# A change to a kernel

A Trainium2 kernel in raw Bass. Each change is traced through the code before it is run; then its result is given, and at the end why.

## The inputs

From the reference program:

~~~python
D_MODEL = 2048
BATCH = 1
SEQ = 256
DEPTH = 1
N_MIXERS = 3
EPS = 1e-6
PLE_DIM = 256
D_FF = -(-8 * D_MODEL // (3 * 256)) * 256
SB_HEAD_DIM = 128
SB_HEADS = D_MODEL // SB_HEAD_DIM
Q_BLOCK = 128
S5_GROUP = 16
S5_GROUPS = D_MODEL // S5_GROUP
S5_STATE = 64
S5_CHUNK = 128
ML_HEADS = 8
ML_QK_DIM = D_MODEL // ML_HEADS // 2
ML_V_DIM = D_MODEL // ML_HEADS
ML_NQK = ML_HEADS * ML_QK_DIM
ML_IN = 2 * ML_NQK + 2 * D_MODEL + 2 * ML_HEADS
ML_CHUNK = 128
N_SB = (DEPTH + 2) // N_MIXERS
N_S5 = (DEPTH + 1) // N_MIXERS
N_ML = DEPTH // N_MIXERS
kernel_name = "hybrid_sb_s5_mlstm_trunk"
_drawn_inputs = setup_inputs
def setup_inputs(seed: int = 0) -> dict:
    key = jax.random.key(seed)
    ks = iter(jax.random.split(key, 40))
    def nrm(shape, scale):
        return jax.random.normal(next(ks), shape, jnp.float32) * scale
    D = D_MODEL
    G, P, GS = S5_GROUPS, S5_STATE, S5_GROUP
    n_idx = jnp.arange(P, dtype=jnp.float32)
    f_bias = jnp.linspace(3.0, 6.0, ML_HEADS, dtype=jnp.float32)
    return {
        "x": nrm((BATCH, SEQ, D), 1.0),
        "p": nrm((DEPTH, BATCH, SEQ, PLE_DIM), 1.0),
        "norm_mix": 1.0 + nrm((DEPTH, D), 0.02),
        "norm_ffn": 1.0 + nrm((DEPTH, D), 0.02),
        "sb_w_in": nrm((N_SB, D, 3 * D), D ** -0.5),
        "sb_q_gain": 1.0 + nrm((N_SB, SB_HEAD_DIM), 0.02),
        "sb_k_gain": 1.0 + nrm((N_SB, SB_HEAD_DIM), 0.02),
        "sb_w_out": nrm((N_SB, D, D), D ** -0.5),
        "s5_w_in": nrm((N_S5, D, D), D ** -0.5),
        "s5_lam_re": -0.5 * jnp.exp(nrm((N_S5, G, P), 0.05)),
        "s5_lam_im": math.pi * n_idx + nrm((N_S5, G, P), 0.05),
        "s5_log_dt": jax.random.uniform(next(ks), (N_S5, G), jnp.float32, math.log(1e-3), math.log(1e-1)),
        "s5_b_re": nrm((N_S5, G, P, GS), (2 * GS) ** -0.5),
        "s5_b_im": nrm((N_S5, G, P, GS), (2 * GS) ** -0.5),
        "s5_c_re": nrm((N_S5, G, GS, P), (2 * P) ** -0.5),
        "s5_c_im": nrm((N_S5, G, GS, P), (2 * P) ** -0.5),
        "s5_d": nrm((N_S5, G, GS), 1.0),
        "s5_w_glu": nrm((N_S5, D, D), D ** -0.5),
        "s5_w_out": nrm((N_S5, D, D), D ** -0.5),
        "ml_w_in": nrm((N_ML, D, ML_IN), D ** -0.5),
        "ml_gate_bias": jnp.concatenate([jnp.zeros((ML_HEADS,), jnp.float32), f_bias])[None, :] + nrm((N_ML, 2 * ML_HEADS), 0.1),
        "ml_head_gain": 1.0 + nrm((N_ML, ML_HEADS, ML_V_DIM), 0.02),
        "ml_w_out": nrm((N_ML, D, D), D ** -0.5),
        "ffn_w_gate": nrm((DEPTH, D, D_FF), D ** -0.5),
        "ffn_w_up": nrm((DEPTH, D, D_FF), D ** -0.5),
        "ffn_w_down": nrm((DEPTH, D_FF, D), D_FF ** -0.5),
        "ple_norm": 1.0 + nrm((DEPTH, D), 0.02),
        "ple_w_gate": nrm((DEPTH, D, D), D ** -0.5),
        "ple_w_proj": nrm((DEPTH, PLE_DIM, D), PLE_DIM ** -0.5),
    }
def setup_inputs(seed=0):
    import zlib
    import numpy as np
    out = dict(_drawn_inputs(seed))
    spreads = {}
    factors = {'norm_mix': 4.145, 'norm_ffn': 4.869, 'sb_q_gain': 8.0, 'sb_k_gain': 8.0, 'ple_norm': 8.0}
    for name, (base, spread) in spreads.items():
        noise = np.random.default_rng([zlib.crc32(name.encode()), seed]).standard_normal(out[name].shape)
        drawn = base * np.exp(spread * noise) if base else spread * noise
        out[name] = __import__('jax').numpy.asarray(drawn.astype(out[name].dtype))
    for name, factor in factors.items():
        out[name] = (out[name] * factor).astype(out[name].dtype)
    return out
~~~

## The kernel

This version passes the check below. Parts that the changes do not touch are left out, as marked.

~~~python
import itertools
from contextlib import ExitStack
import numpy as np
import concourse.bass as bass
from concourse import mybir
F32 = mybir.dt.float32
F32R = mybir.dt.float32r
ACT = mybir.ActivationFunctionType
ALU = mybir.AluOpType
AX_X = mybir.AxisListType.X
P = 128
NT = 512
# ... lines 13 to 15 left out
RING = 4
EPS = 1e-6
ROW = 512
def trunk(nc, x_in, p_in, g_mix, g_ffn, w_in, g_q, g_k, w_o, w_gate, w_up, w_down, g_ple, w_pg, w_pp, out):
    _, SEQ, D = x_in.shape
    TB = SEQ // P
    KD = D // P
    FF = w_gate.shape[1]
    KF = FF // P
    KP = w_pp.shape[0] // P
    HD = g_q.shape[1]
    HEADS = D // HD
    HG = NT // HD
    GROUPS = HEADS // HG
    XN = D // NT
    FN = FF // NT
    CB = NT // P
    assert TB == 2 and HD == P and D % NT == 0 and FF % NT == 0 and KP == 2 and KD == 16 and HG == 4
    D_UNITS = [[2 * i, 2 * i + 1] for i in range(KD // 2)]
    F_UNITS = [[2 * i, 2 * i + 1] for i in range(KF // 2)]
    G_UNITS = D_UNITS
    DU, FU, EU = len(D_UNITS), len(F_UNITS), len(G_UNITS) + 1
    AU = 3 * DU
    CU = 2 * DU
# ... lines 40 to 42 left out
    B_END = [B_HEAD.index((t, D_UNITS[7])) for t in range(BT)]
    assert all(n % RING == 0 for n in (AU, CU, XN * FU, XN * EU, BH, DU))
    A0 = 0
# ... lines 46 to 61 stand in the diff
    E_TURN, E_UNITS = 2, 4
    E_HI, E_LO = E_TURN + E_UNITS, E_TURN + E_UNITS + 1
    B_LEFT = [(0, B_P0 + 1), (1, B_P1 + 1), (2, 1), (1, B_P1 + 2)]
    A_HEAD = [(0, 0), (1, 0), (0, 1), (1, 1)] + [(0, k) for k in range(2, DU)] + [(1, k) for k in range(2, DU)] + [(2, k) for k in range(DU)]
    X_AT = [A_HEAD.index((0, k)) for k in range(DU)]
    Q_END = A_HEAD.index((0, DU - 1))
# ... lines 68 to 74 stand in the diff
    assert sorted(C_HEAD) == [(part, k) for part in range(2) for k in range(DU)]
    A_EVERY = 3
# ... lines 77 to 80 left out
    K_NORM, K_TURN, K_UNITS, K_SPLIT = 20, 20, 4, 0
    Q = 32
# ... lines 83 to 88 stand in the diff
    with ExitStack() as ctx:
        def sb(name, shape, dt=F32, where=ctx):
            return where.enter_context(nc.sbuf_tensor(name, shape, dt, align_bytes=32))
        def row(name, shape, dt=F32, where=ctx):
            return where.enter_context(nc.sbuf_tensor(name, shape, dt, align_bytes=ROW))
        def sem(name):
            return ctx.enter_context(nc.semaphore(name))
        x = row("x", [P, TB, D])
        xT = [row("xT_hi", [P, KD, SEQ], F32R), row("xT_lo", [P, KD, SEQ], F32R)]
        pT = [row("pT_hi", [P, KP, SEQ], F32R), row("pT_lo", [P, KP, SEQ], F32R)]
        raw = row("raw", [P, RING, 2, NT])
        w_parts = [row("w_hi", [P, RING, 2, NT], F32R), row("w_lo", [P, RING, 2, NT], F32R)]
        stage = row("stage", [P, TB, NT])
        ident = row("ident", [P, P])
        junk = sb("junk", [P, NT])
        gains = sb("gains", [P, 3 * KD + 2])
        MIX, FFN, PLE, QG, KG = 0, KD, 2 * KD, 3 * KD, 3 * KD + 1
# ... lines 106 to 109 left out
        rstd = sb("rstd", [P, TB])
        rstd2 = sb("rstd2", [P, TB])
# ... lines 112 to 115 left out
        with ExitStack() as attention:
# ... lines 117 to 137 left out
            k_side = squares[:, :, :].rearrange("p t n -> p (t n)").rearrange("p (h s) -> p h s", h=HG)
            softplus = at("softplus", [P, 3 * P])
# ... lines 140 to 146 stand in the diff
        x_sides = [side[:, :, :].rearrange("p c s -> p (c s)").rearrange("p (t a c i) -> p t a c i", t=TB, a=QN, c=CB),
# ... lines 148 to 153 stand in the diff
        acc.append([R, Z])
# ... lines 155 to 160 stand in the diff
        unit_used = sem("unit_used")
        half_landed = [sem(f"half_landed{u}") for u in range(SPLIT)]
# ... lines 163 to 167 left out
        half_done = sem("half_done")
        acc_free = [[sem(f"acc_free{i}{tb}") for tb in range(TB)] for i in range(3)]
        x_loaded = [sem(f"x_loaded{r}") for r in range(KD // 2)]
        p_loaded = sem("p_loaded")
        p_side_ready = sem("p_side_ready")
        p_hi_ready = sem("p_hi_ready")
        pT_ready = sem("pT_ready")
# ... lines 175 to 188 left out
        k_hi_ready = sem("k_hi_ready")
        kT_ready = sem("kT_ready")
# ... lines 191 to 196 stand in the diff
        side_hi_ready = sem("side_hi_ready")
        side_lo_ready = sem("side_lo_ready")
# ... lines 199 to 222 left out
        sig_ready = sem("sig_ready")
# ... lines 224 to 226 left out
        def left(eng, pair, tiles):
            for tb in range(TB):
                eng.wait_ge(acc_free[pair][tb], tiles)
        def done(tile):
            return tile % 2, tile // 2 + 1
        def slot(u):
            return u % RING
        block = ctx.enter_context(nc.Block())
        @block.sync
# ... lines 236 to 242 stand in the diff
            def store_weights(h, i):
                sp.wait_ge(weight_blocks, h + 1)
                if h >= 2:
                    sp.wait_ge(weight_moved[i % 2], 16 * QN * (h // 2))
                sp.dma_start(w_scratch[i % 2][:, :, :], w_blocks[i % 2][:, :, :, :].rearrange("p b k i -> p b (k i)")
                             ).then_inc(weight_stored[i % 2], 16)
            def fetch_weights(h, i):
                sp.wait_ge(weight_stored[i % 2], 16 * (h // 2 + 1))
# ... lines 251 to 304 left out
            def move_x(step):
                for t in range(XN):
# ... lines 307 to 311 left out
                    if step == B_FETCH[t]:
                        sp.wait_ge(x_stored, 16 * (t + 1))
                        if t > 1:
                            sp.wait_ge(x_side_lo_ready, t - 1)
                        for b in range(QN):
                            sp.dma_start(x_sides[t % 2][b * Q:(b + 1) * Q, :, :, :, :].rearrange("j t a c i -> j t a (c i)"),
                                         x_scratch[t % 2][:, :, b, :].rearrange("(a j) t n -> j t a n", j=Q)).then_inc(x_fetched, 16)
            for u in range(DU):
                load(B2 + u, u, D_UNITS[u], w_o[:, LAST * NT:(LAST + 1) * NT])
                move_x(u)
# ... lines 322 to 334 stand in the diff
                    if k < EU - 1:
                        load(E0 + n * EU + u, n * EU + u, G_UNITS[k], w_pg[:, bass.ts(n, NT)])
                    else:
                        load(E0 + n * EU + u, n * EU + u, list(range(KP)), w_pp[:, bass.ts(n, NT)])
            def store_out(n):
                for tb in range(TB):
                    sp.wait_ge(x_final, n * TB + tb + 1)
# ... lines 342 to 358 left out
        def _(pool):
# ... lines 360 to 418 left out
            for i in range(HG):
# ... lines 420 to 425 stand in the diff
            act.dma_start(mix_rows[:, :], g_mix[0, :].rearrange("(c p) -> c p", p=P)).then_inc(mix_loaded, 16)
# ... lines 427 to 434 stand in the diff
                act.wait_ge(T_ready, r + 1)
                for k in range(2):
                    c = 2 * r + k
                    last = act.activation(xT[0][:, c, :], T[r % 2][:, k, :], ACT.Copy, scale=gains[:, MIX + c:MIX + c + 1])
                last.then_inc(turned_hi, 1)
# ... lines 440 to 459 left out
            def x_side_hi(t):
                act.wait_ge(x_fetched, 16 * QN * (t + 1))
                for i in range(CB):
                    c = t * CB + i
                    last = act.activation(xT[0][:, c, :].rearrange("p (m i) -> p m i", i=Q),
                                          x_sides[t % 2][:, :, :, i, :].rearrange("p t a i -> p (t a) i"), ACT.Copy,
                                          scale=gains[:, FFN + c:FFN + c + 1])
                last.then_inc(x_side_hi_ready, 1)
# ... lines 468 to 474 left out
            def square_tile(t, pair, tiles, done):
                left(act, pair, tiles)
                for tb in range(TB):
                    act.wait_ge(x_ssq_ready, done * TB + tb)
                    act.activation(junk[:, :], x[:, tb, bass.ts(t, NT)], ACT.Square,
                                   accum_out=x_ssq[:, bass.ds(t, 1), tb:tb + 1].rearrange("p a b -> p (a b)")).then_inc(x_ssq_ready, 1)
# ... lines 481 to 565 left out
            def tiles_of_b(step):
                for t in range(XN):
                    if step == B_SQUARE[t]:
                        square_tile(t, *B_LEFT[t], XN + t)
                    if step == B_HI[t]:
                        x_side_hi(t)
            for u in range(DU):
# ... lines 573 to 622 stand in the diff
                        act.wait_ge(half_done, TE + 2 * n + (2 if n == 0 else 1))
                    else:
                        act.wait_ge(unit_used, U + 1)
                    act.activation(stage[:, tb, :], acc[0][tb][:, :], ACT.Sigmoid,
                                   scale=rstd[:, tb:tb + 1]).then_inc(acc_free[0][tb], 1)
            def embed(n, first=False):
                U0 = E0 + n * EU
# ... lines 630 to 642 left out
        def _(dve):
# ... lines 644 to 809 left out
            def add_residual(t, tile, U, pair, sums):
                dve.wait_ge(x_ssq_ready, sums * TB)
                for tb in range(TB):
# ... lines 813 to 816 left out
                    part = x[:, tb, bass.ts(t, NT)]
# ... lines 818 to 824 left out
                attend(u - B_FROM, GROUPS - 1)
            def turn_side(k, i, n, pair, tiles, t=None):
# ... lines 827 to 833 stand in the diff
                    source = stage[a * Q:(a + 1) * Q, :, :] if t is None else x[a * Q:(a + 1) * Q, :, bass.ts(t, NT)]
                    last = dve.transpose(
                        side[b * Q:(b + 1) * Q, :, :].rearrange("p c (t s) -> p t c s", t=TB)[:, :, :, a * Q:(a + 1) * Q],
                        source.rearrange("p t (c s) -> p t c s", s=P)[:, :, :, b * Q:(b + 1) * Q])
                if i == n - 1:
                    last.then_inc(side_ready, 1)
# ... lines 840 to 868 left out
            def tiles_of_b(step):
                for t in range(XN):
                    if step == B_LO[t]:
                        x_side_lo(t)
                    if step == B_ADD[t]:
                        add_residual(t, TBO + t, C0 - 1 if t == LAST else B0 + B_END[t], B_LEFT[t][0], XN)
                    if step == B_BLOCK[t]:
                        block_x(t)
            for u in range(DU):
# ... lines 878 to 896 stand in the diff
            def turn_p(i):
                if i == 0:
                    dve.wait_ge(p_loaded, 16)
                    dve.wait_ge(x_ssq_ready, 2 * XN * TB)
                for a, b in QUADRANTS[i * QN * QN // P_STEPS:(i + 1) * QN * QN // P_STEPS]:
                    last = dve.transpose(
                        p_side[b * Q:(b + 1) * Q, :, :].rearrange("p k (t s) -> p t k s", t=TB)[:, :, :, a * Q:(a + 1) * Q],
                        p_sb[a * Q:(a + 1) * Q, :, :].rearrange("p t (k s) -> p t k s", s=P)[:, :, :, b * Q:(b + 1) * Q])
                if i == P_STEPS - 1:
                    last.then_inc(p_side_ready, 1)
# ... lines 907 to 933 stand in the diff
                    lo(D0 + n * FU + u, n * FU + u, 2)
                    if u == 1:
                        if first:
                            times_up(FN - 1, D0 - 1)
# ... lines 938 to 944 stand in the diff
                        if u == TURN_LO:
                            side_lo(P_TURN + n - 1, n - 1, PLE)
# ... lines 947 to 998 left out
        def _(pe):
# ... lines 1000 to 1115 left out
            for u, (t, blocks) in enumerate(B_HEAD):
# ... lines 1117 to 1122 left out
                products(B0 + u, u, oT, blocks, pair, blocks[0] == 0, blocks[-1] == KD - 1, tiles - 1)
            pair, tiles = B_LEFT[LAST]
# ... lines 1125 to 1145 stand in the diff
            def embed(n, first=False):
                for u in range(EU):
                    U = E0 + n * EU + u
                    k = E_HEAD[u] if first else u
                    if k < EU - 1:
                        if first:
                            pe.wait_ge(side_lo_ready, P_TURN + G_UNITS[k][-1] // CB + 1)
# ... lines 1153 to 1191 left out
def kernel(**inputs):
# ... lines 1193 to 1196 left out
    for name in _INS:
# ... lines 1198 to 1201 left out
        args.append(nc.dram_tensor(f"in_{name}", a.shape, mybir.dt.from_np(a.dtype), kind="ExternalInput").ap())
# ... lines 1203 to 1206 left out
~~~

## The check

Each version is built for the chip and then run in the instruction-level simulator with its race detector on. The run must end, and the outputs must be finite and agree with the reference within bounds. A version can fail by a data race, a semaphore race, a deadlock, NaN or inf, wrong values, a read of memory that it has not written, or a refusal by the build. The simulator fills memory that was never written with NaN and refuses most reads of bytes that still belong to an earlier tile.

## Change 1, to the kernel above

~~~diff
--- before.py
+++ after.py
@@ -46,16 +46,37 @@
     B0 = A0 + GROUPS * AU
     B2 = B0 + BH
     C0 = B2 + (XN - BT) * DU
-    D0 = C0 + FN * CU
+    PAIRS, KH = 3, KD // 2
+    KINDS = "SNNNSNNN"
+    SM, NM = KINDS.count("S"), KINDS.count("N")
+    AT = [4 * KINDS[:i].count("S") + 2 * KINDS[:i].count("N") for i in range(KH + 1)]
+    S_AT, N_AT = [a for a, kind in zip(AT, KINDS) if kind == "S"], [a for a, kind in zip(AT, KINDS) if kind == "N"]
+    MU = AT[KH]
+    MATRICES = 2 * PAIRS
+    AFTER_PAIRS = 2 + 2 * PAIRS
+    BEFORE_PAIRS, FS = 2, 5
+    C2 = C0 + BEFORE_PAIRS * CU
+    C8 = C2 + MATRICES * MU
+    D0 = C8 + (FS - BEFORE_PAIRS) * CU
+    SQ, NQ = MATRICES * SM, MATRICES * NM
+    assert FN == FS + 2 * PAIRS and MU % RING == 0 and NQ % 2 == 0
+    def s_unit(s, i):
+        return C2 + s // SM * MU + S_AT[s % SM] + i
+    def n_unit(n, i):
+        return C2 + n // NM * MU + N_AT[n % NM] + i
+    def standard(j):
+        return (j, C0 + j * CU) if j < BEFORE_PAIRS else (j - 2 * PAIRS, C8 + (j - AFTER_PAIRS) * CU)
+    def loads_before(U):
+        return U if U < C2 else U - (C8 - C2)
     E0 = D0 + XN * FU
     TA, TBO = 0, 3 * GROUPS
     TC = TBO + XN
-    TD = TC + 2 * FN
+    TD = TC + 2 * FS
     TE = TD + XN
     B_P0, B_P1 = 3 * GROUPS // 2, 3 * GROUPS // 2
     C_P0, C_P1 = B_P0 + 1, B_P1 + 2
-    D_P0 = C_P0 + FN
-    E_P0, E_P1 = D_P0 + XN, C_P1 + FN
+    D_P0 = C_P0 + FS
+    E_P0, E_P1 = D_P0 + XN, C_P1 + FS
     X_ROUNDS = KD // 2
     P_FROM, P_STEPS = 11, 4
     E_HEAD = [EU - 1] + list(range(EU - 1))
@@ -68,7 +89,7 @@
     assert sorted(A_HEAD) == [(part, k) for part in range(3) for k in range(DU)] and SPLIT == 3
     LAST = XN - 1
     HALF = NT // 2
-    H_TURN, P_TURN = 0, FN
+    P_TURN = 0
     C_HEAD = [(part, 2 * k + i) for k in range(2) for part in range(2) for i in range(2)]
     C_HEAD += [(part, k) for part in range(2) for k in range(4, 8)]
     GATE_END = C_HEAD.index((0, DU - 1))
@@ -83,6 +104,9 @@
     QN = P // Q
     QUADRANTS = list(itertools.product(range(QN), range(QN)))
     TURN_AT, TURN_UNITS = 2, 5
+    H_BLOCK, H_STORE, H_FETCH, H_HI, H_LO = 1, 6, 8, 8, 9
+    S_FROM, S_HI, S_LO = 2, 11, 12
+    SIG_AT = 5, 7, 9, 15
     TURN_HI, TURN_LO = TURN_AT + TURN_UNITS + 1, TURN_AT + TURN_UNITS + 2
     B_ADD, B_SQUARE, B_BLOCK = (0, 1, 3, 11), (2, 4, 6, 13), (0, 4, 7, 11)
     B_STORE, B_FETCH, B_HI, B_LO = (5, 9, 12, 16), (7, 11, 14, 18), (7, 10, 13, 17), (8, 11, 14, 18)
@@ -140,7 +164,17 @@
             neg_log_1m = at("neg_log_1m", [P, 3 * P])
             behind = at("behind", [P, 3 * P])
             carried = at("carried", [P, 3 * P])
-        hT = [row("hT_hi", [P, KF, SEQ], F32R), row("hT_lo", [P, KF, SEQ], F32R)]
+        HF = 6 * CB
+        hT = [[row("hT_hi0", [P, HF, SEQ], F32R), row("hT_lo0", [P, HF, SEQ], F32R)]]
+        with ExitStack() as pairs:
+            S = [row("tokens_hi", [P, 4, SM, P], F32R, pairs), row("tokens_lo", [P, 4, SM, P], F32R, pairs)]
+            T13, T24 = row("T13", [P, 2, NT], F32, pairs), row("T24", [P, 2, NT], F32, pairs)
+            raw_n = row("raw_n", [P, 2, 2, NT], F32, pairs)
+            spare = row("spare", [P, 4, NT], F32, pairs)
+            stage2, part_a, part_b = spare[:, 0:2, :], spare[:, 2, :], spare[:, 3, :]
+            A32 = raw_n[:, 0, :, :].rearrange("p a n -> p (a n)").rearrange("p (a c s) -> p a c s", a=4, s=P)
+            S32 = spare[:, 0:2, :].rearrange("p a n -> p (a n)").rearrange("p (a c s) -> p a c s", a=4, s=P)
+        hT.append([row("hT_hi1", [P, KF - HF, SEQ], F32R), row("hT_lo1", [P, KF - HF, SEQ], F32R)])
         side = row("side", [P, CB, SEQ])
         p_sb = row("p_sb", [P, TB, KP * P])
         p_side = junk[:, :].rearrange("p (k s) -> p k s", k=KP)
@@ -148,6 +182,14 @@
                    row("x_side", [P, TB, QN, CB, Q])[:, :, :, :, :]]
         x_blocks = stage[:, :, :].rearrange("p t (b n) -> p t b n", b=QN)
         x_scratch = [nc.dram_tensor(f"x_scratch{i}", [P, TB, QN, CB * Q], F32, kind="Internal").ap() for i in range(2)]
+        n_raw = [raw[:, 2, :, :], raw[:, 3, :, :], raw_n[:, 0, :, :], raw_n[:, 1, :, :]]
+        part_1 = p_sb[:, :, :].rearrange("p t n -> p (t n)")
+        h_blocks = side[:, :, :].rearrange("p c s -> p (c s)").rearrange("p (t b n) -> p t b n", t=TB, b=QN)
+        h_side = x_sides[1]
+        h_scratch = x_scratch[0]
+        def hidden_blocks(a, j):
+            c = j * CB
+            return hT[0][a][:, c:c + CB, :] if c < HF else hT[1][a][:, c - HF:c - HF + CB, :]
         acc = [[ctx.enter_context(nc.psum_tensor(f"acc{i}{tb}", [P, NT], F32)) for tb in range(TB)] for i in range(2)]
         Z = ctx.enter_context(nc.psum_tensor("Z", [P, NT], F32))
         R = ctx.enter_context(nc.psum_tensor("R", [P, NT], F32))
@@ -155,6 +197,20 @@
         T = [ctx.enter_context(nc.psum_tensor(f"T{i}", [P, 2, SEQ], F32)) for i in range(2)]
         O = T[1]
         Zs = [Z, T[0][:, :, :].rearrange("p a s -> p (a s)")]
+        P1, P2, P3, P4, P5, P6, P7, P8 = range(8)
+        banks = [Z[:, :], acc[0][0][:, :], acc[1][0][:, :], acc[0][1][:, :], R[:, :]]
+        banks += [t[:, :, :].rearrange("p a s -> p (a s)") for t in T] + [acc[1][1][:, :]]
+        product_read = [sem(f"product_read{i}") for i in range(8)]
+        s_landed = sem("s_landed")
+        n_landed = [sem(f"n_landed{i}") for i in range(4)]
+        differences_ready = sem("differences_ready")
+        tokens_step = sem("tokens_step")
+        tokens_hi_ready = sem("tokens_hi_ready")
+        tokens_ready = sem("tokens_ready")
+        pair_sig_ready = sem("pair_sig_ready")
+        pair_gated = sem("pair_gated")
+        pair_sum_ready = sem("pair_sum_ready")
+        pair_multiplied = sem("pair_multiplied")
         landed = [sem(f"landed{s}") for s in range(RING)]
         hi_ready = sem("hi_ready")
         lo_ready = sem("lo_ready")
@@ -191,6 +247,11 @@
         x_blocks_ready = sem("x_blocks_ready")
         x_stored = sem("x_stored")
         x_fetched = sem("x_fetched")
+        h_blocks_ready = sem("h_blocks_ready")
+        h_stored = sem("h_stored")
+        h_fetched = sem("h_fetched")
+        h_hi_ready = sem("h_hi_ready")
+        h_lo_ready = sem("h_lo_ready")
         x_side_hi_ready = sem("x_side_hi_ready")
         x_side_lo_ready = sem("x_side_lo_ready")
         side_ready = sem("side_ready")
@@ -236,7 +297,7 @@
         def _(sp):
             def load(U, u, blocks, columns):
                 n = len(blocks)
-                if not isinstance(U, int) or U >= RING:
+                if U >= RING:
                     sp.wait_ge(lo_ready, U - RING + 1)
                 src = columns[blocks[0] * P:(blocks[0] + n) * P, :].rearrange("(k p) n -> p k n", p=P)
                 sp.dma_start(raw[:, slot(u), 0:n, :], src).then_inc(landed[slot(u)], 16)
@@ -322,13 +383,81 @@
             for u, (part, k) in enumerate(C_HEAD):
                 load(C0 + u, u, D_UNITS[k], (w_gate, w_up)[part][:, 0:NT])
                 move_x(DU + u)
-            with nc.Fori(1, FN, engines=[mybir.EngineType.SP], hint_back_edge=True) as j:
+            def store_hidden(j):
+                sp.wait_ge(h_blocks_ready, TB * (j + 1))
+                if j > 0:
+                    sp.wait_ge(h_fetched, 16 * QN * j)
+                else:
+                    sp.wait_ge(x_fetched, 16 * QN * XN)
+                sp.dma_start(h_scratch[:, :, :, :], h_blocks).then_inc(h_stored, 16)
+            def fetch_hidden(j):
+                sp.wait_ge(h_stored, 16 * (j + 1))
+                if j > 0:
+                    sp.wait_ge(h_lo_ready, j)
+                else:
+                    sp.wait_ge(x_side_lo_ready, XN)
+                for b in range(QN):
+                    sp.dma_start(h_side[b * Q:(b + 1) * Q, :, :, :, :].rearrange("j t a c i -> j t a (c i)"),
+                                 h_scratch[:, :, b, :].rearrange("(a j) t n -> j t a n", j=Q)).then_inc(h_fetched, 16)
+            def load_tile(j, stores, fetches):
                 for part, w in enumerate((w_gate, w_up)):
-                    for u in range(DU):
-                        load(C0 + j * CU + part * DU + u, u, D_UNITS[u], w[:, bass.ts(j, NT)])
+                    for k in range(DU):
+                        u = part * DU + k
+                        load(standard(j)[1] + u, u, D_UNITS[k], w[:, j * NT:(j + 1) * NT])
+                        if u in stores:
+                            store_hidden(stores[u])
+                        if u in fetches:
+                            fetch_hidden(fetches[u])
+            def pair_columns(matrix, c):
+                first = BEFORE_PAIRS + matrix // 2 * 2
+                w = (w_gate, w_up)[matrix % 2]
+                return w[c * P:(c + 1) * P, first * NT:(first + 2) * NT].rearrange("p (a n) -> p a n", n=NT)
+            def load_s(s):
+                sp.wait_ge(lo_ready, s_unit(s - 1, 3) + 1 if s > 0 else C2 - 2)
+                for i in range(2):
+                    sp.dma_start(raw[:, i, :, :], pair_columns(s // SM, s % SM + KH * i)).then_inc(s_landed, 16)
+            def load_n(n):
+                for i in range(2):
+                    m = 2 * n + i
+                    if m < 2:
+                        sp.wait_ge(lo_ready, C2 - 1 + m)
+                    elif m < 4:
+                        sp.wait_ge(tokens_step, 8)
+                    else:
+                        sp.wait_ge(lo_ready, n_unit(n - 2, i) + 1)
+                    sp.dma_start(n_raw[m % 4], pair_columns(n // NM, SM + n % NM + KH * i)).then_inc(n_landed[m % 4], 16)
+            load_tile(1, {H_STORE: 0}, {H_FETCH: 0})
+            load_s(0)
+            load_n(0)
+            load_n(1)
+            for n in range(NQ):
+                matrix, k = divmod(n, NM)
+                tile = matrix if matrix > 0 else 1
+                s = matrix * SM + k // (NM // SM)
+                if k % (NM // SM) == 0 and s + 1 < SQ:
+                    load_s(s + 1)
+                if n + 2 < NQ:
+                    load_n(n + 2)
+                if matrix % 2 == 0:
+                    if k == 1:
+                        store_hidden(tile)
+                    if k == 2:
+                        fetch_hidden(tile)
+                    if matrix > 0 and k == 3:
+                        store_hidden(tile + 1)
+                    if matrix > 0 and k == 4:
+                        fetch_hidden(tile + 1)
+            A = AFTER_PAIRS
+            load_tile(A, {10: A - 2, 14: A - 1}, {12: A - 2})
+            load_tile(A + 1, {H_STORE: A}, {1: A - 1, H_FETCH: A})
+            load_tile(A + 2, {H_STORE: A + 1}, {H_FETCH: A + 1})
             for n in range(XN):
                 for u in range(FU):
                     load(D0 + n * FU + u, n * FU + u, F_UNITS[u], w_down[:, bass.ts(n, NT)])
+                    if n == 0 and u == H_STORE:
+                        store_hidden(FN - 1)
+                    if n == 0 and u == H_FETCH:
+                        fetch_hidden(FN - 1)
             def load_gate(n):
                 for u in range(EU):
                     k = E_HEAD[u] if n == 0 else u
@@ -420,6 +549,23 @@
                 keep_seen((GROUPS - 1) * HG + i, i)
             heads_end = NORM_STEPS + 2 * GROUPS * HEAD_STEPS
             norm(1, heads_end)
+            def differences(s):
+                a, b = 0, 1
+                pool.wait_ge(s_landed, 32 * (s + 1))
+                if s == 0:
+                    pool.wait_ge(tokens_ready, 1)
+                else:
+                    pool.wait_ge(lo_ready, s_unit(s - 1, 0) + 1)
+                pool.tensor_tensor(T13[:, 0, :], raw[:, a, 1, :], raw[:, a, 0, :], ALU.subtract).then_inc(differences_ready, 1)
+                pool.tensor_tensor(T13[:, 1, :], raw[:, b, 1, :], raw[:, a, 1, :], ALU.subtract).then_inc(differences_ready, 1)
+                if s > 0:
+                    pool.wait_ge(lo_ready, s_unit(s - 1, 2) + 1)
+                pool.wait_ge(differences_ready, 4 * s + 1)
+                pool.tensor_tensor(T24[:, 0, :], raw[:, b, 1, :], T13[:, 0, :], ALU.subtract).then_inc(differences_ready, 1)
+                pool.wait_ge(differences_ready, 4 * s + 3)
+                pool.tensor_tensor(T24[:, 1, :], raw[:, b, 0, :], T24[:, 0, :], ALU.subtract).then_inc(differences_ready, 1)
+            for s in range(SQ):
+                differences(s)
             norm(2, heads_end + NORM_STEPS)
         @block.scalar
         def _(act):
@@ -427,8 +573,8 @@
             act.wait_ge(consts_ready, 1)
             act.preload_act_table_set("natural_log_exp_and_others")
             def hi(U, u, n):
-                act.wait_ge(landed[slot(u)], 16 * (U // RING + 1) if isinstance(U, int) else U * (16 // RING) + 16 - slot(u) * (16 // RING))
-                if not isinstance(U, int) or U >= RING:
+                act.wait_ge(landed[slot(u)], 16 * (loads_before(U) // RING + 1))
+                if U >= RING:
                     act.wait_ge(unit_used, U - RING + 1)
                 act.activation(w_parts[0][:, slot(u), 0:n, :], raw[:, slot(u), 0:n, :], ACT.Copy).then_inc(hi_ready, 1)
             def turn_x(r):
@@ -573,50 +719,111 @@
                 hi(B2 + u, u, 2)
                 tiles_of_b(u)
             def hidden_hi(j):
-                act.wait_ge(side_ready, H_TURN + j + 1)
-                act.activation(hT[0][:, bass.ds(j * CB, CB), :], side[:, :, :], ACT.Copy).then_inc(side_hi_ready, 1)
+                act.wait_ge(h_fetched, 16 * QN * (j + 1))
+                act.activation(hidden_blocks(0, j).rearrange("p c (m i) -> p c m i", i=Q),
+                               h_side.rearrange("p t a c i -> p c (t a) i"), ACT.Copy).then_inc(h_hi_ready, 1)
             def gate_up(j, first=False):
-                U0 = C0 + j * CU
+                A = AFTER_PAIRS
+                s, U0 = standard(j)
                 for u in range(CU):
                     hi(U0 + u, u, 2)
-                    if j == 2 and u == 0:
-                        act.wait_ge(p_side_ready, 1)
-                        act.activation(pT[0][:, :, :], p_side, ACT.Copy).then_inc(p_hi_ready, 1)
-                    if first:
-                        tiles_of_b(DU + u)
-                    if not first and u == TURN_HI:
+                    for t in range(XN):
+                        if first and u == B_HI[t] - 2 * DU:
+                            x_side_hi(t)
+                    if first and u == 3:
+                        square_tile(LAST, *B_LEFT[LAST], 2 * XN - 1)
+                    if (j == 1 or j > A) and u == H_HI:
                         hidden_hi(j - 1)
+                    if j == 1 and u == S_HI:
+                        act.wait_ge(tokens_step, 8)
+                        act.activation(S[0][:, :, :, :], S32[:, :, :, :], ACT.Copy).then_inc(tokens_hi_ready, 1)
+                    if j == A and u == 13:
+                        hidden_hi(A - 2)
+                    if j == A + 1 and u == 2:
+                        hidden_hi(A - 1)
                     end = GATE_END if first else DU - 1
                     if u == end + 3:
                         act.wait_ge(rstd_ready, 2)
                         if not first:
-                            act.wait_ge(side_ready, H_TURN + j)
+                            act.wait_ge(h_blocks_ready, TB * (j - 1 if j == A else j))
                         for tb in range(TB):
                             if tb == 0:
-                                act.wait_ge(half_done, TC + 2 * j + 1)
+                                act.wait_ge(half_done, TC + 2 * s + 1)
                             else:
                                 act.wait_ge(unit_used, U0 + end + 1)
                             act.activation(stage[:, tb, :], acc[0][tb][:, :], ACT.Sigmoid,
                                            scale=rstd[:, tb:tb + 1]).then_inc(sig_ready, 1)
+            def pair_hi(matrix, v):
+                U = C2 + matrix * MU + v
+                k = max(i for i in range(KH) if AT[i] <= v)
+                i = v - AT[k]
+                act.wait_ge(unit_used, U - RING + 1)
+                if KINDS[k] == "S":
+                    s = matrix * SM + S_AT.index(AT[k])
+                    if i == 0 or i == 2:
+                        act.wait_ge(differences_ready, 4 * s + 2 + i)
+                    else:
+                        act.wait_ge(s_landed, 32 * (s + 1))
+                    source = (T13[:, :, :], raw[:, 0:2, 0, :], T24[:, :, :], raw[:, 1:2, 1, :])[i]
+                    n = 1 if i == 3 else 2
+                else:
+                    m = 2 * (matrix * NM + N_AT.index(AT[k])) + i
+                    act.wait_ge(n_landed[m % 4], 16 * (m // 4 + 1))
+                    source, n = n_raw[m % 4], 2
+                act.activation(w_parts[0][:, slot(U), 0:n, :], source, ACT.Copy).then_inc(hi_ready, 1)
+            def keep_product(matrix):
+                act.wait_ge(unit_used, C2 + matrix * MU + S_AT[-1] + 2)
+                if matrix == 0:
+                    act.wait_ge(p_side_ready, 1)
+                else:
+                    act.wait_ge(product_read[P2], matrix)
+                    act.wait_ge(pair_multiplied, 4 * (matrix // 2))
+                act.activation(part_1, banks[P1], ACT.Copy).then_inc(product_read[P1], 1)
+            def pair_sigmoid(matrix, i):
+                q = matrix // 2
+                act.wait_ge(product_read[(P2, P4, P3, P8)[i]], matrix)
+                act.wait_ge(pair_gated, 4 * q + i)
+                if i == 0 and q == 0:
+                    act.wait_ge(pT_ready, 1)
+                if i == 0 and q > 0:
+                    act.wait_ge(pair_multiplied, 4 * q)
+                act.activation(junk[:, :], (stage, stage2)[i // 2][:, i % 2, :], ACT.Sigmoid,
+                               scale=rstd[:, i % 2:i % 2 + 1]).then_inc(pair_sig_ready, 1)
+            def pair_matrix(matrix):
+                for v in range(MU):
+                    pair_hi(matrix, v)
+                    if matrix == 0 and v == 0:
+                        act.wait_ge(p_side_ready, 1)
+                        act.activation(pT[0][:, :, :], p_side, ACT.Copy).then_inc(p_hi_ready, 1)
+                    if matrix % 2 == 0 and v == 14:
+                        hidden_hi(matrix if matrix > 0 else 1)
+                    if matrix % 2 == 1 and matrix > 1 and v == 4:
+                        hidden_hi(matrix)
+                    if matrix % 2 == 1 and v in SIG_AT:
+                        pair_sigmoid(matrix, SIG_AT.index(v))
+                    if v == S_AT[-1] + 6:
+                        keep_product(matrix)
             gate_up(0, first=True)
-            for j in range(1, FN):
+            gate_up(1)
+            for matrix in range(MATRICES):
+                pair_matrix(matrix)
+            for j in range(AFTER_PAIRS, FN):
                 gate_up(j)
             def down(n, first=False):
                 for u in range(FU):
                     hi(D0 + n * FU + u, n * FU + u, 2)
                     if u == 3 and not first:
                         square_tile(n - 1, 0, D_P0 + n, 2 * XN + n - 1)
-                    if u == TURN_HI:
-                        if first:
-                            hidden_hi(FN - 1)
-                        else:
+                    if first and u == H_HI:
+                        hidden_hi(FN - 1)
+                    if not first and u == TURN_HI:
                             side_hi(P_TURN + n - 1, n - 1, PLE)
             down(0, first=True)
             for n in range(1, XN):
                 down(n)
             def gate_out(n, U):
                 act.wait_ge(rstd_ready, 3)
-                act.wait_ge(side_ready, P_TURN)
+                act.wait_ge(h_blocks_ready, TB * FN)
                 act.wait_ge(x_final, n * TB)
                 for tb in range(TB):
                     if tb == 0:
@@ -827,7 +1034,7 @@
                 if i == 0:
                     left(dve, pair, tiles)
                     if k == 0:
-                        dve.wait_ge(x_side_lo_ready, XN)
+                        dve.wait_ge(h_lo_ready, FN)
                     else:
                         dve.wait_ge(side_lo_ready, k)
                 for a, b in QUADRANTS[i * QN * QN // n:(i + 1) * QN * QN // n]:
@@ -878,19 +1085,30 @@
                 lo(B2 + u, u, 2)
                 tiles_of_b(u)
             def hidden_lo(j):
-                dve.wait_ge(side_hi_ready, H_TURN + j + 1)
-                dve.tensor_tensor(hT[1][:, bass.ds(j * CB, CB), :], side[:, :, :],
-                                  hT[0][:, bass.ds(j * CB, CB), :].bitcast(F32), ALU.subtract).then_inc(side_lo_ready, 1)
-            def hidden(j, u):
-                if TURN_AT <= u < TURN_AT + TURN_UNITS:
-                    turn_side(H_TURN + j, u - TURN_AT, TURN_UNITS, 1, C_P1 + j + 1)
-                if u == TURN_LO:
-                    hidden_lo(j)
+                dve.wait_ge(h_hi_ready, j + 1)
+                dve.tensor_tensor(hidden_blocks(1, j).rearrange("p c (m i) -> p c m i", i=Q),
+                                  h_side.rearrange("p t a c i -> p c (t a) i"),
+                                  hidden_blocks(0, j).rearrange("p c (m i) -> p c m i", i=Q).bitcast(F32),
+                                  ALU.subtract).then_inc(h_lo_ready, 1)
+            def block_hidden(j):
+                if BEFORE_PAIRS <= j < AFTER_PAIRS:
+                    dve.wait_ge(pair_multiplied, 4 * (j // 2))
+                else:
+                    left(dve, 1, C_P1 + standard(j)[0] + 1)
+                if j > 0:
+                    dve.wait_ge(h_stored, 16 * j)
+                else:
+                    dve.wait_ge(x_side_lo_ready, XN)
+                source = stage2 if BEFORE_PAIRS <= j < AFTER_PAIRS and j % 2 else stage
+                for tb in range(TB):
+                    dve.transpose(h_blocks[:, tb, :, :].rearrange("p b (c i) -> p b c i", i=Q),
+                                  source[:, tb, :].rearrange("p (c b j) -> p b c j", b=QN, j=Q)).then_inc(h_blocks_ready, 1)
             def times_up(j, U):
+                s = standard(j)[0]
                 for tb in range(TB):
-                    dve.wait_ge(acc_free[0][tb], C_P0 + j + 1)
+                    dve.wait_ge(acc_free[0][tb], C_P0 + s + 1)
                     if tb == 0:
-                        dve.wait_ge(half_done, TC + 2 * j + 2)
+                        dve.wait_ge(half_done, TC + 2 * s + 2)
                     else:
                         dve.wait_ge(unit_used, U + 1)
                     dve.tensor_tensor(stage[:, tb, :], stage[:, tb, :], acc[1][tb][:, :], ALU.mult).then_inc(acc_free[1][tb], 1)
@@ -907,27 +1125,141 @@
             def p_lo():
                 dve.wait_ge(p_hi_ready, 1)
                 dve.tensor_tensor(pT[1][:, :, :], p_side, pT[0][:, :, :].bitcast(F32), ALU.subtract).then_inc(pT_ready, 1)
+            def tokens(i):
+                if i < 4:
+                    c, tb = KH * (i // 2), i % 2
+                    part = [xT[a][:, c:c + SM, tb * P:(tb + 1) * P].bitcast(F32) for a in range(2)]
+                    dve.tensor_tensor(A32[:, i, :, :], *part, ALU.add).then_inc(tokens_step, 1)
+                    return
+                a11, a21, a12, a22 = [A32[:, n, :, :] for n in range(4)]
+                s1, s2, s3, s4 = [S32[:, n, :, :] for n in range(4)]
+                dve.wait_ge(tokens_step, i)
+                if i == 4:
+                    dve.tensor_tensor(s1, a21, a22, ALU.add).then_inc(tokens_step, 1)
+                elif i == 5:
+                    dve.tensor_tensor(s2, s1, a11, ALU.subtract).then_inc(tokens_step, 1)
+                elif i == 6:
+                    dve.tensor_tensor(s3, a11, a21, ALU.subtract).then_inc(tokens_step, 1)
+                else:
+                    dve.tensor_tensor(s4, a12, s2, ALU.subtract).then_inc(tokens_step, 1)
+            def tokens_lo():
+                dve.wait_ge(tokens_hi_ready, 1)
+                dve.tensor_tensor(S[1][:, :, :, :], S32[:, :, :, :], S[0][:, :, :, :].bitcast(F32),
+                                  ALU.subtract).then_inc(tokens_ready, 1)
+            def pair_lo(matrix, v):
+                U = C2 + matrix * MU + v
+                k = max(i for i in range(KH) if AT[i] <= v)
+                i = v - AT[k]
+                if KINDS[k] == "S":
+                    source = (T13[:, :, :], raw[:, 0:2, 0, :], T24[:, :, :], raw[:, 1:2, 1, :])[i]
+                    n = 1 if i == 3 else 2
+                else:
+                    source, n = n_raw[(2 * (matrix * NM + N_AT.index(AT[k])) + i) % 4], 2
+                dve.wait_ge(hi_ready, U + 1)
+                dve.tensor_tensor(w_parts[1][:, slot(U), 0:n, :], source, w_parts[0][:, slot(U), 0:n, :].bitcast(F32),
+                                  ALU.subtract).then_inc(lo_ready, 1)
+            def combine(matrix, v):
+                U0 = C2 + matrix * MU
+                up = matrix % 2 == 1
+                now = 4 * (matrix // 2)
+                def add(to, a, bank, signal):
+                    dve.tensor_tensor(to, a, banks[bank], ALU.add).then_inc(signal, 1)
+                first = S_AT[-1] + 7
+                if v == first:
+                    dve.wait_ge(product_read[P1], matrix + 1)
+                    dve.wait_ge(unit_used, U0 + S_AT[-1] + 3)
+                    add(part_a, part_1, P6, product_read[P6])
+                if v == first + 1:
+                    dve.wait_ge(product_read[P6], matrix + 1)
+                    add(part_b, part_a, P7, product_read[P7])
+                if v == first + 2:
+                    dve.wait_ge(product_read[P7], matrix + 1)
+                    add(junk[:, :] if up else stage2[:, 1, :], part_b, P5, product_read[P5])
+                    add(part_a, part_a, P5, product_read[P5])
+                if v == MU + 2:
+                    dve.wait_ge(unit_used, U0 + MU)
+                    add(part_1 if up else stage[:, 0, :], part_1, P2, product_read[P2])
+                    add(part_b if up else stage[:, 1, :], part_b, P4, product_read[P4])
+                if v == MU + 3:
+                    dve.wait_ge(product_read[P5], 2 * matrix + 2)
+                    add(part_a if up else stage2[:, 0, :], part_a, P3, product_read[P3])
+                    to = junk[:, :] if up else stage2[:, 1, :]
+                    add(to, to, P8, product_read[P8])
+                if up and v in (MU + 4, MU + 5):
+                    dve.wait_ge(pair_gated, now + 4)
+                    for i in (2 * (v - MU) - 8, 2 * (v - MU) - 7):
+                        dve.wait_ge(product_read[(P2, P4, P3, P8)[i]], matrix + 1)
+                        part = (stage, stage2)[i // 2][:, i % 2, :]
+                        dve.tensor_tensor(part, part, (part_1, part_b, part_a, junk[:, :])[i],
+                                          ALU.mult).then_inc(pair_multiplied, 1)
+            def pair_gate(matrix, i):
+                part = (stage, stage2)[i // 2][:, i % 2, :]
+                dve.wait_ge(pair_sig_ready, 4 * (matrix // 2) + i + 1)
+                dve.scalar_tensor_tensor(out=part, in0=part, scalar=rstd2[:, i % 2:i % 2 + 1], in1=junk[:, :],
+                                         op0=ALU.mult, op1=ALU.mult).then_inc(pair_gated, 1)
+            def pair_matrix(matrix):
+                for v in range(MU):
+                    pair_lo(matrix, v)
+                    combine(matrix, v)
+                    if matrix > 0:
+                        combine(matrix - 1, MU + v)
+                    if matrix == 0 and v == 2:
+                        times_up(1, C2 - 1)
+                        p_lo()
+                    if matrix % 2 == 0:
+                        tile = matrix if matrix > 0 else 1
+                        if v == 7:
+                            block_hidden(tile)
+                        if v == 14:
+                            hidden_lo(tile)
+                        if matrix > 0 and v == 15:
+                            block_hidden(tile + 1)
+                    else:
+                        if matrix > 1 and v == 5:
+                            hidden_lo(matrix)
+                        if v - 1 in SIG_AT:
+                            pair_gate(matrix, SIG_AT.index(v - 1))
             def gate_up(j, first=False):
-                U0 = C0 + j * CU
+                A = AFTER_PAIRS
+                s, U0 = standard(j)
                 for u in range(CU):
                     lo(U0 + u, u, 2)
-                    if j == 1 and P_FROM <= u < P_FROM + P_STEPS:
-                        turn_p(u - P_FROM)
-                    if j == 2 and u == 2:
-                        p_lo()
-                    if u == 1 and not first:
-                        times_up(j - 1, U0 - 1)
+                    if j == 1 or j > A:
+                        if u == 1:
+                            times_up(j - 1, U0 - 1)
+                        if u == H_BLOCK:
+                            block_hidden(j - 1)
+                        if j == A + 1 and u == 3:
+                            hidden_lo(A - 1)
+                        if u == H_LO:
+                            hidden_lo(j - 1)
+                    if j == 1:
+                        if S_FROM <= u < S_FROM + 8:
+                            tokens(u - S_FROM)
+                        if u == S_LO:
+                            tokens_lo()
+                        if P_FROM <= u < P_FROM + P_STEPS:
+                            turn_p(u - P_FROM)
+                    if j == A:
+                        combine(MATRICES - 1, MU + u)
+                        if u == 5:
+                            block_hidden(A - 2)
+                        if u == 8:
+                            block_hidden(A - 1)
+                        if u == 13:
+                            hidden_lo(A - 2)
                     if first:
-                        tiles_of_b(DU + u)
-                    else:
-                        hidden(j - 1, u)
+                        tiles_of_b(2 * DU + u)
                     if u == (GATE_END if first else DU - 1) + 3:
                         for tb in range(TB):
-                            dve.wait_ge(sig_ready, TB * j + tb + 1)
+                            dve.wait_ge(sig_ready, TB * s + tb + 1)
                             dve.scalar_tensor_tensor(out=stage[:, tb, :], in0=acc[0][tb][:, :], scalar=rstd2[:, tb:tb + 1],
                                                      in1=stage[:, tb, :], op0=ALU.mult, op1=ALU.mult).then_inc(acc_free[0][tb], 1)
             gate_up(0, first=True)
-            for j in range(1, FN):
+            gate_up(1)
+            for matrix in range(MATRICES):
+                pair_matrix(matrix)
+            for j in range(AFTER_PAIRS, FN):
                 gate_up(j)
             def down(n, first=False):
                 for u in range(FU):
@@ -938,7 +1270,10 @@
                         else:
                             add_residual(n - 1, TD + n - 1, D0 + n * FU - 1, 0, 2 * XN)
                     if first:
-                        hidden(FN - 1, u)
+                        if u == H_BLOCK:
+                            block_hidden(FN - 1)
+                        if u == H_LO:
+                            hidden_lo(FN - 1)
                     else:
                         if TURN_AT <= u < TURN_AT + TURN_UNITS:
                             turn_side(P_TURN + n - 1, u - TURN_AT, TURN_UNITS, 0, D_P0 + n, n - 1)
@@ -1125,21 +1460,72 @@
             for u in range(DU):
                 products(B2 + u, u, oT, D_UNITS[u], pair, u == 0, u == DU - 1, tiles - 1)
             def gate_up(j, first=False):
+                s, U0 = standard(j)
                 for u in range(CU):
                     part, k = C_HEAD[u] if first else divmod(u, DU)
                     if first and part == 0:
                         pe.wait_ge(x_side_lo_ready, D_UNITS[k][-1] // CB + 1)
-                    products(C0 + j * CU + u, u, xT, D_UNITS[k], part, k == 0, k == DU - 1, (C_P0, C_P1)[part] + j)
+                    if j == AFTER_PAIRS and k == 0:
+                        for bank in ((P2, P4), (P3, P8))[part]:
+                            pe.wait_ge(product_read[bank], MATRICES)
+                    products(U0 + u, u, xT, D_UNITS[k], part, k == 0, k == DU - 1, (C_P0, C_P1)[part] + s)
+            def bank_left(matrix, bank):
+                if matrix > 0:
+                    pe.wait_ge(product_read[bank], matrix * (2 if bank == P5 else 1))
+                elif bank in (P2, P4):
+                    pe.wait_ge(acc_free[0][bank == P4], C_P0 + BEFORE_PAIRS)
+                elif bank in (P3, P8):
+                    pe.wait_ge(acc_free[1][bank == P8], C_P1 + BEFORE_PAIRS)
+            def three_terms(bank, tokens, U, i, start, stop):
+                for n, (a, w) in enumerate(TERMS):
+                    last = pe.matmul(banks[bank], tokens[a], w_parts[w][:, slot(U), i, :],
+                                     start=(start and n == 0), stop=(stop and n == 2))
+                return last
+            def seven_products(matrix, k):
+                low = [a[:, k, :] for a in xT]
+                high = [a[:, k + KH, :] for a in xT]
+                a11, a12, a22 = [a[:, 0:P] for a in low], [a[:, 0:P] for a in high], [a[:, P:2 * P] for a in high]
+                s1, s2, s3, s4 = [[a[:, n, k, :] for a in S] for n in range(4)]
+                for i, factors in enumerate((((P5, s1), (P7, s3)), ((P1, a11), (P2, a12)), ((P6, s2), (P4, a22)), ((P3, s4),))):
+                    U = s_unit(matrix * SM + k, i)
+                    pe.wait_ge(lo_ready, U + 1)
+                    for n, (bank, factor) in enumerate(factors):
+                        if k == 0:
+                            bank_left(matrix, bank)
+                        last = three_terms(bank, factor, U, n, k == 0, k == SM - 1 and bank in (P1, P5, P6, P7))
+                    last.then_inc(unit_used, 1)
+            def eight_products(matrix, k):
+                for i in range(2):
+                    U = n_unit(matrix * NM + k, i)
+                    c = SM + k + KH * i
+                    pe.wait_ge(lo_ready, U + 1)
+                    for tb, n, bank in ((0, 0, P2), (0, 1, P3), (1, 0, P4), (1, 1, P8)):
+                        first = k == 0 and i == 0 and bank == P8
+                        if first:
+                            bank_left(matrix, bank)
+                        last = three_terms(bank, [a[:, c, tb * P:(tb + 1) * P] for a in xT], U, n, first,
+                                           k == NM - 1 and i == 1)
+                    last.then_inc(unit_used, 1)
             gate_up(0, first=True)
-            with nc.Fori(1, FN, engines=[mybir.EngineType.PE], hint_back_edge=True) as j:
+            gate_up(1)
+            pe.wait_ge(tokens_ready, 1)
+            for matrix in range(MATRICES):
+                for k, kind in enumerate(KINDS):
+                    if kind == "S":
+                        seven_products(matrix, KINDS[:k].count("S"))
+                    else:
+                        eight_products(matrix, KINDS[:k].count("N"))
+            for j in range(AFTER_PAIRS, FN):
                 gate_up(j)
             def down(n, first=False):
                 for u in range(FU):
                     if first and u == 0:
-                        pe.wait_ge(side_lo_ready, H_TURN + FN - 1)
+                        pe.wait_ge(h_lo_ready, FN - 1)
                     if first and F_UNITS[u][0] == KF - CB:
-                        pe.wait_ge(side_lo_ready, H_TURN + FN)
-                    products(D0 + n * FU + u, n * FU + u, hT, F_UNITS[u], 0, u == 0, u == FU - 1, D_P0 + n)
+                        pe.wait_ge(h_lo_ready, FN)
+                    c, rest = F_UNITS[u][0], F_UNITS[u][0] >= HF
+                    c -= HF * rest
+                    products(D0 + n * FU + u, n * FU + u, hT[rest], [c, c + 1], 0, u == 0, u == FU - 1, D_P0 + n)
             down(0, first=True)
             for n in range(1, XN):
                 down(n)
~~~

### Trace

1. The diff, hunk by hunk.
- Constants: the unit map becomes C0, C2, C8, D0, E0, with token, block and store step numbers. `B_ADD`, `B_SQUARE`, `B_BLOCK`, `B_STORE`, `B_FETCH`, `B_HI`, `B_LO` stay as context.
- SBUF: `hT` splits into `hT[0]` and `hT[1]`; a `pairs` stack (tokens, T13, T24, raw_n, spare) lies under `hT[1]`. Aliases: `part_1` on p_sb, `h_blocks` on side, `h_side` on `x_sides[1]`.
- PSUM: eight `banks` over Z, R, T and acc. Semaphores: product_read, s_landed, n_landed, h_* and pair_*.
- SP: store/fetch of hidden tiles, `load_s`, `load_n`.
- Pool: `differences` between norm(1) and norm(2).
- ACT: `pair_hi`, `keep_product`, `pair_sigmoid`; in `gate_up(0, first=True)` the call `tiles_of_b(DU + u)` is replaced.
- DVE: tokens, combine, pair_gate; in the first gate `tiles_of_b(DU + u)` becomes `tiles_of_b(2 * DU + u)`.
- PE: seven and eight products; `down` indexes the split `hT`.

2. Numbers. KD=16, DU=8, D_FF=5632, FN=11, XN=4, CU=16. KINDS gives SM=2, NM=6, AT=[0,4,6,8,10,14,16,18,20], MU=20. C8-C2=120, and 5+6=11 meets the assert. The 120 units are a multiple of RING, so `loads_before` keeps landed counts aligned.

3. Are the products algebraically right? T13 holds B12-B11 and B22-B12; T24 holds T2=B22-T1 and B21-T2. P4=a22*(B21-T2) carries the sign that the add needs. `combine` forms P1+P2, P1+P6+P7+P4, P1+P6+P5+P3 and P1+P6+P7+P5+P8. For a gate matrix they land in stage[0], stage[1], stage2[0] and stage2[1], matching token halves and column tiles. The N units add the same four quadrants to P2, P4, P3, P8. The arithmetic closes.

4. Does the `hT[1]` overlay fit? pairs takes 4096*2+4096*2+8192+8192=32768 B; hT[1] takes 2*20480=40960 B. hT[0] is 49152 B, so the sum 90112 B equals the former `hT`. Tile 7's low part covers stage2, but `hidden_lo(7)` at u=3 of the next tile waits `h_hi_ready` 8, and so, through tile 7's fetch and store, for `block_hidden(7)` at u=8 of tile 8.

5. Are raw slots reused too early? `load_s(0)` waits lo_ready C2-2, which covers unit C2-3 in slot 1. m=0 and m=1 wait C2-1 and C2. m=2 and m=3 overwrite A32's bytes or the other half of raw_n after `tokens_step` 8, when all token steps are done. For m=4 on, the wait is on the unit that last read the slot. These close.

6. Does the pair phase deadlock on its own? PE's P2 in matrix 1 needs `product_read[P2]` 1, given by DVE at v=2. There `pair_lo` needs hi of unit 22, which waits unit_used C2+19, a count reached by matrix 0. P3's read at v=3 likewise needs only earlier units. SP's `store_hidden(2)` at k=1 follows `block_hidden` at v=7, for which n up to 13 is already loaded. No cycle appears.

7. The first gate. How many steps does the B2 loop cover? ACT and DVE both keep
`for u in range(DU):` ... `tiles_of_b(u)`,
so steps 0 to 7. SP does `move_x(u)` there and `move_x(DU + u)` in the first gate, steps 8 to 23. The passing engines continued at DU+u, the same numbering. `C0 = B2 + (XN - BT) * DU` with DU loads of column tile LAST means BT=3, so B2 really has only 8 units.

8. DVE now continues with `tiles_of_b(2 * DU + u)`: steps 16 to 31. Steps 8 to 15 are not run. By the tables:
- `B_LO = (8, 11, 14, 18)`: t=0, 1, 2 are lost; t=3 falls at u=2.
- `B_ADD = (0, 1, 3, 11)`: t=3, the residual of LAST, is lost.
- `B_BLOCK = (0, 4, 7, 11)`: t=3 is lost.

9. ACT runs `x_side_hi(t)` only at `u == B_HI[t] - 2 * DU`. With (7, 10, 13, 17) that gives -9, -6, -3 and 1. t=0 ran at step 7 of B2; t=1 and t=2 never run; t=3 comes at u=1. `square_tile(LAST, ...)` is hard-placed at u=3.

10. Could another line supply the missing calls? The DVE definition of `x_side_lo` lies in left-out lines 840 to 868, directly above `tiles_of_b`, and the printed call sites are in `tiles_of_b` alone. The B2 loop and the gate are printed in full in the diff, and neither covers steps 8 to 15. Nothing printed restores them.

11. Follow the waits. PE begins the gate: C_HEAD[0] is (0, 0), so `pe.wait_ge(x_side_lo_ready, D_UNITS[k][-1] // CB + 1)` asks for 1//4+1=1. No `x_side_lo(0)` has been issued, so the value is 0 and PE stops before unit C0.

12. Could the later `x_side_lo(3)` release it? DVE reaches it at u=2, after x_side_hi(3). ACT issues that at u=1 and first waits `x_fetched` 16*4*4=256. SP fetches t=0 at step 7 and t=1 at step 11, then at step 14 for t=2 waits `x_side_lo_ready` t-1=1. That is 0 too. So x_fetched stays at no more than 128, and ACT stops at u=1. In addition, tile 3's block was lost, so the t=3 store at step 16 would have no block signal to follow.

13. DVE at u=2 executes `lo(U0 + 2)`, which needs ACT's third hi of the gate; ACT is stuck at u=1. Every engine in this chain therefore waits: PE on DVE, SP on DVE, ACT on SP, DVE on ACT. Pool's norm(1) likewise lacks the square sums of LAST. This does not depend on timing.

14. Weighing: the Strassen part, aliases and hidden pipeline raised nothing that stays open. The lost steps 8 to 15 stall the program at the first gate unit on every schedule, before any pair code runs. No wrong value or race in later code can be met first. The forecast is a deadlock, with unseen helper lines as the only small doubt.

Verdict before the run: it deadlocks (chance of passing: 4 in 100).

### Result

The version deadlocked.

~~~text
DeadlockException: Deadlock detected!
simulate(): machine quiescent with 30 timeline(s) still parked — deadlock:
  core 0 I-1375: parked on SemWait { wait: SyncWait { sync_type: semaphore, id: 185, ant_name: Some("x_ssq_ready"), wait_mode: sem_ge_imm, wait_value: Some(16), wait_reg: None }, receive_overhead_ns: 35 }
  core 0 I-2305: parked on SemWait { wait: SyncWait { sync_type: semaphore, id: 174, ant_name: Some("x_fetched"), wait_mode: sem_ge_imm, wait_value: Some(256), wait_reg: None }, receive_overhead_ns: 8 }
[cut]
~~~

## Trying a fix

Steps 8, 9, 12 and 13 found this fault. `I-2305`, `x_fetched` 256, is ACT's `x_side_hi(3)`; `I-1375`, `x_ssq_ready` 16, is likely Pool's `norm(1)`. Both engines need numbering from `DU + u`, which also restores the LAST square to `B_SQUARE`.

~~~diff
--- before.py
+++ after.py
@@ -728,9 +728,6 @@
                 for u in range(CU):
                     hi(U0 + u, u, 2)
-                    for t in range(XN):
-                        if first and u == B_HI[t] - 2 * DU:
-                            x_side_hi(t)
-                    if first and u == 3:
-                        square_tile(LAST, *B_LEFT[LAST], 2 * XN - 1)
+                    if first:
+                        tiles_of_b(DU + u)
                     if (j == 1 or j > A) and u == H_HI:
                         hidden_hi(j - 1)
@@ -1250,5 +1247,5 @@
                             hidden_lo(A - 2)
                     if first:
-                        tiles_of_b(2 * DU + u)
+                        tiles_of_b(DU + u)
                     if u == (GATE_END if first else DU - 1) + 3:
                         for tb in range(TB):
~~~

Steps 8 to 23 now run on ACT and DVE, matching SP's `move_x(DU + u)`, so every `x_side` part, the LAST residual and its square are supplied. The first gate regains the order that passed before. The patch adds no bytes or counts. The remaining risk is the pair phase, which the deadlock hid: its bank waits, aliased buffers and left-out norm lines have never been run. The printed waits there appear to close. Chance of passing: 84 in 100.

The patched version passed the check.

The pass confirms that steps 8 to 23 on ACT and DVE close the deadlock and that the pair phase then runs clean in the simulator; the patched version was not run on a chip. It cures the fault; the calls it restores bring back their own waits, and it adds none that the kernel which passed before lacked in the first gate. It gives up the change's placement of the LAST square: u=3 becomes u=5. Neither hunk was tested alone. Assigning `norm(1)` rests on left-out lines. The try is wrong that the left-out norm lines had never been run: they are untouched by the change, and the kernel that passed before it ran them.

## Why change 1 failed

The rule comes from the code: a wait for a count needs all its increments, so every step that a table names must be executed once by the engine that owes it. Before the change, ACT and DVE both called `tiles_of_b(DU + u)` in the first gate, the numbering of SP's `move_x(DU + u)`. A chip would hang too (not run); the Trainium skill's page on debugging hangs names unsatisfiable semaphore waits as a cause.

The trace in hindsight. The verdict and its cause were right. Steps 7 to 9 decided it by matching eight B2 steps against the start at `2 * DU`; step 11 gave the first unmet wait.

Step 12 is false at "at step 14 for t=2 waits `x_side_lo_ready` t-1=1": SP does not get there. `load(C0 + u, ...)` at u=6 comes before `move_x` of step 14 and needs lo_ready C0+3, while DVE, stuck at u=2, leaves it at C0+2. The bound of 128 still holds.

Step 10 rested on left-out lines for `x_side_lo`, and step 13's norm(1) on an unseen body. The patched version changes no pair code and passes, which agrees with step 14 that the pair part left nothing open.

To carry over. When a step-numbered schedule is split over several loops and one loop's length or offset is edited, list the steps each engine really executes and check every table entry against them, including the engines whose offset did not change.
